# A change to a kernel

A Trainium2 kernel in raw Bass. Each change is traced through the code before it is run; then its result is given, and at the end why.

## The inputs

From the reference program:

~~~python
D_MODEL = 1024
BATCH = 1
SEQ = 128
DEPTH = 2
DEC_BATCH = 1
DEC_SEQ = 256
PAST_LEN = 128
GRID_W = 64
EPS = 1e-6
NEG_BIG = -1e30
ATTN_QBLK = 128
A_HEADS = 4
A_DIM = 32
ROPE_BASE = 10000.0
B_HEADS = 4
B_DK = 64
B_DV = 64
B_CHUNK = 32
C_HEADS = 4
C_DIM = 64
NA_WIN_H = 8
NA_WIN_W = 16
NA_QW = 16
NA_KW = NA_QW + NA_WIN_W
D_GROUPS = 4
D_GROUP_DIM = 64
A_W = A_HEADS * 2 * A_DIM
B_KW = B_HEADS * B_DK
B_VW = B_HEADS * B_DV
C_W = C_HEADS * C_DIM
D_W = D_GROUPS * D_GROUP_DIM
MIX_W = A_W + B_VW + C_W + D_W
PROJ_SPLITS = (A_W, A_W, A_W, B_KW, B_KW, B_KW, B_VW, B_VW, C_W, C_W, C_W, D_W)
PROJ_W = 3 * A_W + 3 * B_KW + 2 * B_VW + 3 * C_W + D_W
N_EXPERTS = 16
N_GROUPS = 4
TOP_K = 2
D_EXPERT = 512
kernel_name = "hybrid_dit_prefix_step"
_drawn_inputs = setup_inputs
def setup_inputs(seed: int = 0) -> dict:
    key = jax.random.key(seed)
    ks = jax.random.split(key, 26)
    f32 = jnp.float32
    nrm = lambda k, shape, s: jax.random.normal(k, shape, f32) * s
    return {
        "x_prompt": nrm(ks[0], (BATCH, SEQ, D_MODEL), 1.0),
        "x_sample": nrm(ks[1], (DEC_BATCH, DEC_SEQ, D_MODEL), 1.0),
        "cache_diff_k": nrm(ks[2], (DEC_BATCH, DEPTH, A_HEADS, PAST_LEN, 2 * A_DIM), 1.0),
        "cache_diff_v": nrm(ks[3], (DEC_BATCH, DEPTH, A_HEADS, PAST_LEN, 2 * A_DIM), 1.0),
        "cache_na_k": nrm(ks[4], (DEC_BATCH, DEPTH, C_HEADS, PAST_LEN, C_DIM), 1.0),
        "cache_na_v": nrm(ks[5], (DEC_BATCH, DEPTH, C_HEADS, PAST_LEN, C_DIM), 1.0),
        "state_hgrn": nrm(ks[6], (DEC_BATCH, DEPTH, 2, B_HEADS, B_DK, B_DV), 0.5),
        "c": nrm(ks[7], (DEC_BATCH, D_MODEL), 1.0),
        "c_ctx": nrm(ks[8], (D_MODEL,), 1.0),
        "norm1_g": 1.0 + nrm(ks[9], (DEPTH, D_MODEL), 0.05),
        "norm2_g": 1.0 + nrm(ks[10], (DEPTH, D_MODEL), 0.05),
        "ada_w": nrm(ks[11], (DEPTH, D_MODEL, 6 * D_MODEL), 0.5 * D_MODEL ** -0.5),
        "ada_b": nrm(ks[12], (DEPTH, 6 * D_MODEL), 0.02),
        "w_in": nrm(ks[13], (DEPTH, D_MODEL, PROJ_W), D_MODEL ** -0.5),
        "w_out": nrm(ks[14], (DEPTH, MIX_W, D_MODEL), MIX_W ** -0.5),
        "diff_lambda": nrm(ks[15], (DEPTH, 4, A_DIM), 0.1),
        "diff_subln_g": 1.0 + nrm(ks[16], (DEPTH, 2 * A_DIM), 0.05),
        "hgrn_lb_logits": nrm(ks[17], (DEPTH, 2, B_KW), 0.5),
        "hgrn_norm_g": 1.0 + nrm(ks[18], (DEPTH, B_DV), 0.05),
        "na_rpb": nrm(ks[19], (DEPTH, C_HEADS, 2 * NA_WIN_H - 1, 2 * NA_WIN_W - 1), 0.5),
        "router_w": nrm(ks[20], (D_MODEL, N_EXPERTS), D_MODEL ** -0.5),
        "router_b": nrm(ks[21], (N_EXPERTS,), 0.01),
        "moe_w_gate": nrm(ks[22], (DEPTH, N_EXPERTS, D_MODEL, D_EXPERT), D_MODEL ** -0.5),
        "moe_w_up": nrm(ks[23], (DEPTH, N_EXPERTS, D_MODEL, D_EXPERT), D_MODEL ** -0.5),
        "moe_w_down": nrm(ks[24], (DEPTH, N_EXPERTS, D_EXPERT, D_MODEL), D_EXPERT ** -0.5),
        "final_norm_g": 1.0 + nrm(ks[25], (D_MODEL,), 0.05),
    }
def setup_inputs(seed=0):
    import zlib
    import numpy as np
    out = dict(_drawn_inputs(seed))
    spreads = {}
    factors = {'state_hgrn': 8.0, 'hgrn_norm_g': 4.049}
    for name, (base, spread) in spreads.items():
        noise = np.random.default_rng([zlib.crc32(name.encode()), seed]).standard_normal(out[name].shape)
        drawn = base * np.exp(spread * noise) if base else spread * noise
        out[name] = __import__('jax').numpy.asarray(drawn.astype(out[name].dtype))
    for name, factor in factors.items():
        out[name] = (out[name] * factor).astype(out[name].dtype)
    return out
~~~

## The kernel

This version passes the check below. Parts that the changes do not touch are left out, as marked.

~~~python
import math
from contextlib import ExitStack
import numpy as np
import concourse.bass as bass
from concourse import mybir
F32 = mybir.dt.float32
U32 = mybir.dt.uint32
ALU = mybir.AluOpType
ACT = mybir.ActivationFunctionType
AX = mybir.AxisListType.X
P = 128
D = 1024
KC = D // P
L = 2
NT = 3
T = NT * P
H = 4
HP = 2
GRID_W = 64
EPS = 1e-6
NE = 16
FE = 512
FC = FE // P
BANKS = 8
# ... lines 25 to 27 left out
NLEV = len(LEVELS)
GRAM = NLEV + 1
DCOLS = 2 * NLEV * P + 4 * P + 2
TINY = 2.0 ** -60
RPB_H, RPB_W = 15, 31
RPER = 2 * GRID_W - 1
ADA_FIRST = [0, 1, 2, 3]
ADA_REST = list(range(4, 12))
WIN_ORDER = [2, 0, 1, 3, 4, 5]
EXP_PER_BODY = 4
# ... lines 38 to 44 left out
AHEAD = [[(l + 1, j) for j in ADA_FIRST if l + 1 < L] for l in range(L)]
# ... lines 46 to 53 left out
    for blk, slot in list(zip(PRE[l], MIX_SLOTS[l])) + [(("expert", l, q), EXPERT_SLOTS[q % SLOTS]) for q in range(3 * NE)]:
# ... lines 55 to 61 left out
ATT = [(m, t, h) for m in "AC" for t in range(NT) for h in range(H)]
# ... lines 63 to 70 left out
WO_ORDER = [0, 1, 4, 5, 6, 7, 2, 3]
AQ, AK, AV, BV, BG, CV, DU = 0, 256, 512, 768, 1024, 1280, 1536
# ... lines 73 to 76 left out
    kind = what[0]
    if kind in ("cq", "ck", "cvdu"):
# ... lines 79 to 86 left out
def attend_jobs(l, i):
    jobs = [("sc", l, i, m) for m in range(2 if ATT[i][0] == "A" else 1)] if i < len(ATT) else []
    jobs += [("pT", l, i - 2)] if 0 <= i - 2 < len(ATT) else []
    return jobs + ([("ao", l, i - 3)] if i >= 3 else [])
def layer_jobs(l):
    jobs = [("mod", 0)] if l == 0 else []
# ... lines 93 to 96 left out
    for u in range(NUNIT):
        jobs += [("kd", l, u)]
        for g in range(PER_UNIT):
# ... lines 100 to 102 left out
            for what in DENSE.get((u, g), []):
                jobs += dense_jobs(l, what)
    jobs += [("bo", l, t, h2) for t in range(NT) for h2 in range(2)]
    for i in range(PER_UNIT * NUNIT, len(ATT) + 3):
# ... lines 107 to 116 stand in the diff
    place, n, uses = {}, 0, [0] * BANKS
    for l in range(L):
        for job in layer_jobs(l):
# ... lines 120 to 123 left out
        for b, kind in enumerate(EJOBS):
# ... lines 125 to 127 left out
def hybrid_step(nc, x_prompt, x_sample, cache_diff_k, cache_diff_v, cache_na_k, cache_na_v, state_hgrn, ada_w, ada_b,
# ... lines 129 to 132 left out
    with ExitStack() as ctx:
        def sb(name, shape, dt=F32):
            return ctx.enter_context(nc.sbuf_tensor(name, shape, dt))
        def sem(name):
            return ctx.enter_context(nc.semaphore(name))
        ring = sb("ring", [P, SLOTS, BLK])
        x = sb("x", [P, NT, D])
        hT = sb("hT", [P, KC, T])
        gate = sb("gate", [P, 2, D])
        big = sb("big", [P, 7168])
        dbuf = sb("dbuf", [P, 2 * DCOLS])
        bbuf = sb("bbuf", [P, 3852])
# ... lines 145 to 148 left out
        bias = sb("bias", [P, H, 2, 4, GRID_W])
# ... lines 150 to 153 left out
        const = sb("const", [P, consts.shape[1]])
        par = sb("par", [P, params.shape[1]])
        wrt = sb("wrt", [P, KC, 2 * NE])
        rbias = sb("rbias", [P, NE])
        gsub = sb("gsub", [P, 2, L, 64])
        modv = sb("modv", [P, L, 6 * KC, 2])
# ... lines 160 to 168 left out
        def carve(buf, at, *shape):
            names = "abcde"[:len(shape)]
            v = buf[:, at:at + int(np.prod(shape))]
            if len(shape) == 1:
                return v
            return v.rearrange(f"p ({' '.join(names)}) -> p {' '.join(names)}", **dict(zip(names, shape)))
# ... lines 175 to 179 left out
        xn = carve(big, 0, NT, D)
        htok = carve(big, 0, NT, D)
# ... lines 182 to 186 left out
        def hidden_half(t, b):
            return htok[:, t, :].rearrange("p (k q a) -> p q k a", k=KC, q=KC)[:, 4 * b:4 * b + 4]
        def by_row(v):
            return v.rearrange("p (q a k) -> p q k a", q=4, k=KC)
        yr = carve(big, 0, NT, 2, D)
        junk = carve(big, 2 * NT * D, D)
# ... lines 193 to 209 left out
        mflat = mprod[:, :, :].rearrange("p a b -> p (a b)")
        diag = carve(mflat, 0, 2, 4, P)
# ... lines 212 to 218 left out
        def cst(*shape):
            v = carve(const, o[0], *shape)
            o[0] += int(np.prod(shape))
            return v
        ident = cst(P)
# ... lines 224 to 228 left out
        ones = cst(P)
        fold = cst(8)
        rank = cst(4)
# ... lines 232 to 237 stand in the diff
        par_lb = carve(par, 2 * L * KC + 48 * L, L, 4)
        par_c = carve(par, 2 * L * KC + 52 * L, KC, 2)
# ... lines 240 to 246 left out
        ss, ms, lnv, rs, nt1, nt2 = (tmp(24) for _ in range(6))
        lbt, omlb = tmp(L, 4), tmp(L, 4)
        lam = tmp(L)
        A1 = tmp(2, KC, 2)
# ... lines 251 to 260 left out
        rtr_at = [0]
        def rtr(*shape):
# ... lines 263 to 269 stand in the diff
        slotf = rtr(NT, 2)
        posn, selm = rtr(NT, NE), rtr(NT, NE)
# ... lines 272 to 278 left out
        full = [sem(f"bank{b}_filled") for b in range(BANKS)]
        free = [sem(f"bank{b}_read_out") for b in range(BANKS)]
        landed = [sem(f"slot{s}_landed") for s in range(SLOTS)]
        d_x, d_const, d_par, d_row, d_out = (sem(n) for n in ("x_landed", "consts_landed", "params_landed", "rows_landed", "outputs_stored"))
        d_st, d_y = sem("scan_states_stored"), sem("y_stored")
        d_tabs, d_nk = sem("masks_and_records_landed"), sem("new_keys_stored")
        d_skew = sem("skew_rows_written")
        d_tab, d_hrow, d_slot, d_lst = (sem(n) for n in ("table_cleared", "hidden_rows_stored", "slots_scattered", "slot_lists_landed"))
        d_yr = [sem(f"expert_rows_landed{t}") for t in range(NT)]
        d_g = [sem(f"gathered{i}") for i in range(2)]
        d_sc = [sem(f"expert_rows_stored{i}") for i in range(2)]
        s_sel, s_pay, s_ovt = (sem(n) for n in ("choices_ready", "slots_ready", "overflow_table_ready"))
        sync_passed, pool_passed = sem("sync_passed"), sem("pool_passed")
        ov = [{k: sem(f"ov{l}_{k}") for k in ("weights_landed", "tensor", "vector", "scalar", "list_landed", "gathered", "stored")} for l in range(L)]
        table = nc.dram_tensor("slot_table", (NE * T, 4), U32, kind="Internal").ap()
        hrow = nc.dram_tensor("hidden_rows", (T, D), F32, kind="Internal").ap()
        yrow = nc.dram_tensor("expert_rows", (2 * T, D), F32, kind="Internal").ap()
        skew = nc.dram_tensor("skew_rows", (L * H * RPB_H, GRID_W, RPER), F32, kind="Internal").ap()
# ... lines 297 to 307 stand in the diff
        s_x, s_rl, s_re, s_y = (sem(n) for n in ("residual_done", "logits_ready", "router_exp_ready", "result_ready"))
        def bank(job, i=0):
            b, nth = place[job]
            return b, nth + i
        def begin(pe, job, i=0):
            b, nth = bank(job, i)
            if place[job][1] > 1:
                pe.wait_ge(free[b], nth - 1)
            return ps[:, b, :]
        def ready(eng, job, i=0):
            b, nth = bank(job, i)
            eng.wait_ge(full[b], nth)
            return ps[:, b, :]
        def moved(eng, job, i=0):
            b, nth = bank(job, i)
            eng.wait_ge(free[b], nth)
        def release(eng, ins, job, i=0):
            b, nth = bank(job, i)
            ins.then_inc(free[b], 1)
            eng.wait_ge(free[b], nth)
# ... lines 328 to 333 left out
        def block_read(sp, blk):
            if blk[0] == "ada":
                sp.wait_ge(s_rows, MOD_ORDER.index(blk[1:]) + 1)
# ... lines 337 to 378 left out
        def _(sp):
            sp.dma_start(par[:, :], params).then_inc(d_par, 16)
            for l in range(L):
                for i_n, blk in enumerate(PRE[l]):
# ... lines 383 to 396 left out
                    sp.dma_start(ring[:, n, :].rearrange("p (k n) -> p k n", k=KC),
                                 src.rearrange("(k p) n -> p k n", p=P)).then_inc(landed[n], 16)
# ... lines 399 to 428 left out
        def _(pool):
            n_pool = [0]
            def step(ins):
                n_pool[0] += 1
                ins.then_inc(ch_pool, 1)
                pool.wait_ge(ch_pool, n_pool[0])
# ... lines 435 to 440 left out
            pool.dma_start(rbias[:, :], router_b.partition_broadcast(P)).then_inc(d_row, 16)
# ... lines 442 to 444 left out
            for l in range(L):
                if l:
                    moved(pool, ("ao", l - 1, len(ATT) - 1))
                for n, src in enumerate((cache_diff_k, cache_diff_v, cache_na_k, cache_na_v)):
                    pool.dma_start(cachek[:, n, :, :], src[0, l].rearrange("h p d -> p h d")).then_inc(d_cache, 16)
# ... lines 450 to 472 left out
                if l == 0:
                    pool.dma_start(skew, rpb_pad.unsqueeze(1).broadcast_to([L * H * RPB_H, GRID_W, RPER])).then_inc(d_skew, 16)
# ... lines 475 to 484 left out
                for h in range(H):
                    for qt in range(2):
                        for r2 in range(2):
                            at = ((l * H + h) * RPB_H + 7 - 2 * qt - r2) * GRID_W * RPER + GRID_W - 1
                            src = bass.AP(skew.tensor, skew.offset + at, [[RPER - 1, GRID_W], [GRID_W * RPER, 4], [1, GRID_W]])
                            pool.dma_start(bias[64 * r2:64 * r2 + 64, h, qt, :, :], src).then_inc(d_bias, 16)
                pool.wait_ge(d_const, 16)
                pool.wait_ge(d_bias, 256 * (l + 1))
                bv3 = bias[:, :, :, :, :].rearrange("p h q r c -> p (h q r) c")
                pool.tensor_tensor(bv3, bv3, namask.unsqueeze(1).broadcast_to([P, 32, GRID_W]), ALU.add).then_inc(s_bias, 1)
# ... lines 495 to 507 left out
                for n, o_ in enumerate((oA, oB)):
# ... lines 509 to 525 left out
                    ins.then_inc(s_post, 1)
# ... lines 527 to 531 left out
                        pool.indirect_dma_start(table, bass.IndirectOffsetOnAxis(slotu[:, t, k:k + 1], 0), pay[:, t, k, :],
                                                None).then_inc(d_slot, 16)
# ... lines 534 to 540 stand in the diff
                gather(1)
                for e in range(NE + 1):
# ... lines 543 to 553 left out
                with pool.If(n_ov > 0):
                    for b in range(2):
                        pool.wait_ge(d_sc[b], 16 * (NE // 2) * (l + 1))
                    with pool.Fori(0, n_ov) as r:
# ... lines 558 to 561 left out
                        pool.indirect_dma_start(xg[0:CAP, 0, :], None, hrow, bass.IndirectOffsetOnAxis(lsto[0:CAP, 0:1], 0)).then_inc(o_["gathered"], 16)
# ... lines 563 to 572 left out
            pool.wait_ge(s_x, NT * 2 * L)
            pool.dma_start(gate[:, 0, :], final_norm_g.partition_broadcast(P)).then_inc(d_fin, 16)
            pool.wait_ge(d_st, 16 * HP * 2 * L)
        @block.scalar
        def _(act):
            n_act = [0]
            def step(ins):
# ... lines 580 to 601 stand in the diff
                        p = ready(act, ("gbc", l, which, s, b))
                        release(act, act.activation(gate[:, s, b * 512:(b + 1) * 512], p, ACT.Copy), ("gbc", l, which, s, b))
            def rows_out(q, rows=rows):
                if q:
# ... lines 606 to 622 stand in the diff
            act.dma_start(x[:, 0, :], x_prompt[0]).then_inc(d_x, 16)
            act.dma_start(x[:, 1:3, :], x_sample[0].rearrange("(t p) d -> p t d", p=P)).then_inc(d_x, 16)
            act.wait_ge(d_par, 16)
            act.activation(e1, par_c, ACT.Exp, scale=-1.0).then_inc(s_expc, 1)
            for l in range(L):
# ... lines 628 to 634 stand in the diff
                    act.activation(lme, lm2, ACT.Exp).then_inc(s_lbe, 1)
                for d in range(2):
                    for hp in range(HP):
                        moved(act, ("z", l, d, hp))
                act.activation(E, Z, ACT.Exp, scale=-1.0).then_inc(s_e, 1)
                def decays(u):
                    act.wait_ge(s_diff, l * len(UNITS) + u + 1)
                    act.activation(dec[u % 2], dec[u % 2], ACT.Exp).then_inc(s_dec, 1)
# ... lines 643 to 675 left out
                def attend(i):
                    if i < len(ATT):
# ... lines 678 to 682 left out
                        if m == "C" and t:
                            act.activation(prob[:, i % 2, 0, 0:nk], prob[:, i % 2, 1, 0:nk], ACT.Exp, bias=nmx[:, i % 2, 0:1],
                                           accum_out=sums[:, i % 2, 0:1]).then_inc(s_pr, 1)
                        else:
                            scale = 32 ** -0.5 if m == "A" else 64 ** -0.5
                            for mp in range(2 if m == "A" else 1):
                                p = ready(act, ("sc", l, i, mp))
                                release(act, act.activation(prob[:, i % 2, mp, 0:nk], p[:, 0:nk], ACT.Exp, scale=scale,
                                                            bias=nmx[:, i % 2, mp:mp + 1],
                                                            accum_out=sums[:, i % 2, mp:mp + 1]), ("sc", l, i, mp))
# ... lines 693 to 695 left out
                    if i >= 3:
# ... lines 697 to 699 left out
                        if i - 3 == FIRST_C:
                            act.wait_ge(d_nk, 16 * (l + 1))
# ... lines 702 to 708 stand in the diff
                act.activation(F, F, ACT.Ln).then_inc(s_lf, 1)
                for hp in range(HP):
                    p = ready(act, ("bq", l, hp))
# ... lines 712 to 731 left out
                for t in range(NT):
                    for h2 in range(2):
                        copy_out(oB[:, t, :].rearrange("p (a b c) -> p a b c", a=HP, b=2)[:, :, h2, :], ("bo", l, t, h2),
# ... lines 735 to 741 stand in the diff
                act.wait_ge(d_st, 16 * HP * 2 * (l + 1))
# ... lines 743 to 759 stand in the diff
                def turned_out(e, at):
                    p = ready(act, ("xt1", l), e)
                    release(act, act.activation(hTg[:, at, 4:8, :].rearrange("p a b -> p (a b)"), p[:, 0:4 * CAP], ACT.Copy), ("xt1", l), e)
# ... lines 763 to 801 left out
        def _(dve):
            n_dve = [0]
            def step(ins):
# ... lines 805 to 828 stand in the diff
                out = modv[:, l, 16 * g:16 * g + 16, :].rearrange("p (b c) s -> p b c s", b=4)
                b = par_ab[:, l, 16 * g:16 * g + 16].rearrange("p (b c) -> p b c", b=4).unsqueeze(3).broadcast_to([P, 4, 4, 2])
                release(dve, dve.tensor_tensor(out, p[:, 0:32].rearrange("p (c b s) -> p b c s", b=4, s=2), b, ALU.add), ("mod", q))
# ... lines 832 to 841 stand in the diff
                a = A1[:, which, :, :]
                sc1 = modv[:, l, (1 + 3 * which) * KC:(2 + 3 * which) * KC, :]
                step(dve.tensor_scalar(a, sc1, 1.0, None, ALU.add))
# ... lines 845 to 860 stand in the diff
                dve.wait_ge(s_dec, l * len(UNITS) + u + 1)
                queries = strided(d_, P, [2 * P, NLEV], [1, P])
                step(dve.tensor_tensor(queries, queries, q0.unsqueeze(1).broadcast_to([P, NLEV, P]), ALU.mult))
# ... lines 864 to 874 left out
                dve.tensor_tensor(d_[:, at:at + P], k0, kT[:, 1, hp, t * P:(t + 1) * P], ALU.add).then_inc(s_X, 1)
# ... lines 876 to 910 left out
            step(dve.reciprocal(e1, e1))
            dve.wait_ge(d_par, 16)
# ... lines 913 to 923 stand in the diff
                    step(dve.tensor_tensor(lbe, par_lb, lbm.unsqueeze(1).broadcast_to([P, L, 4]), ALU.subtract))
                    step(dve.tensor_tensor(lamt[:, :, 0::2, :], lamt[:, :, 0::2, :], lamt[:, :, 1::2, :], ALU.mult))
# ... lines 926 to 960 left out
                def attend(i):
                    if i < len(ATT):
# ... lines 963 to 975 left out
                        else:
                            nm = 2 if m == "A" else 1
                            scale = 32 ** -0.5 if m == "A" else 64 ** -0.5
# ... lines 979 to 981 left out
                            dve.tensor_scalar(nmx[:, i % 2, 0:nm], mx[:, i % 2, 0:nm], -scale, None, ALU.mult).then_inc(s_mx, 1)
                    if 1 <= i <= len(ATT):
# ... lines 984 to 996 left out
                        else:
                            dve.reciprocal(rsum[:, j % 4, 0:1], sums[:, j % 2, 0:1]).then_inc(s_w, 1)
# ... lines 999 to 1003 left out
                def head_means(n):
                    c = slice(12 * n, 12 * n + 12)
                    dve.wait_ge(s_sq, 2 * l + n + 1)
                    step(dve.tensor_reduce(ss[:, c], squares.rearrange("p t (h c) -> p (t h) c", h=H), AX, ALU.add))
# ... lines 1008 to 1015 stand in the diff
                    exponents(dve, step, l, u)
# ... lines 1017 to 1042 left out
                p = ready(dve, ("mT", l, 2))
                release(dve, dve.tensor_copy(hT[:, 2, :], p[:, 0:T]), ("mT", l, 2))
# ... lines 1045 to 1068 stand in the diff
                dve.wait_ge(s_re, l + 1)
                step(dve.tensor_scalar(score, score, 1.0, None, ALU.add))
# ... lines 1071 to 1186 left out
                for t in range(NT):
                    dve.wait_ge(d_yr[t], 16 * (l + 1))
                    y = yr[:, t, 0, :]
                    step(dve.tensor_tensor(y, y, yr[:, t, 1, :], ALU.add))
# ... lines 1191 to 1197 stand in the diff
        def _(pe):
            def slot(l, kind, j):
                blk = (kind, l, j)
                pe.wait_ge(landed[SLOT_OF[blk]], 16 * NTH[blk])
                return ring[:, SLOT_OF[blk], :].rearrange("p (k n) -> p k n", k=KC)
            def fill(ins, job, i=0):
                ins.then_inc(full[bank(job, i)[0]], 1)
# ... lines 1205 to 1208 left out
            def mod_rows(l, j):
                w, q, b = slot(l, "ada", j).rearrange("p k n -> p (k n)"), group(l, j), j % 4
                if b == 0 and q:
                    pe.wait_ge(free[MOD_BANK], q)
                for k in range(2):
                    for n in range(4):
                        c = 32 * n
                        ins = pe.matmul(ps[c:c + 32, MOD_BANK, :], scp[:, 2 * b + k, :], w[:, 2048 * k + 512 * n:2048 * k + 512 * (n + 1)],
                                        start=(b == 0 and k == 0), stop=(b == 3 and k == 1), tile_position=(0, c))
                ins.then_inc(s_rows, 1)
# ... lines 1219 to 1225 left out
            def gate_spread(l, which):
                for n in range(4):
# ... lines 1228 to 1241 stand in the diff
                    moved(pe, ("hT", n, k))
            def by_token(l, w, job, t, c0, c1):
# ... lines 1244 to 1249 left out
            for l in range(L):
                if l == 0:
                    for j in ADA_FIRST:
                        mod_rows(0, j)
                    pe.wait_ge(d_const, 16)
# ... lines 1255 to 1314 left out
                            kw = {"tile_position": (r.start, 0)} if m == "A" else {}
# ... lines 1316 to 1417 left out
                def mixed_turned(c):
                    src = (oA, oB, oC)[c // 2]
                    transposes(("mT", l, c), [src[:, t, (c % 2) * P:(c % 2 + 1) * P] for t in range(NT)])
                def projected(b, t, p, ks):
                    w = slot(l, "wout", b)
                    for k in ks:
                        ins = pe.matmul(p, hT[:, k, t * P:(t + 1) * P], w[:, k, :], start=(k == WO_ORDER[0]), stop=(k == WO_ORDER[-1]))
                    return ins
                pe.wait_ge(s_post, 2 * l + 1)
# ... lines 1427 to 1440 left out
                pe.wait_ge(s_post, 2 * l + 2)
                for c in (2, 3):
                    mixed_turned(c)
                for c in (2, 3):
# ... lines 1445 to 1481 stand in the diff
                sel = selm.rearrange("p t e -> p (t e)")
                pe.matmul(p[:, 0:NT * NE], tri, sel, start=True, stop=False)
# ... lines 1484 to 1503 left out
                def expert(i, es, first=False, last=False, next_=True):
                    e = i * EXP_PER_BODY + es
                    def block(kind, back, kc):
                        if first or last:
                            blk = ("expert", l, queue_place(kind, e - back))
                            pe.wait_ge(landed[SLOT_OF[blk]], 16 * NTH[blk])
                        else:
                            blk = ("expert", l, 3 * (EXP_PER_BODY + es) + {"a": -1, "u": 0, "dn1": 1}[kind])
                            per_body = 3 * EXP_PER_BODY // SLOTS
                            pe.wait_ge(landed[SLOT_OF[blk]], i * (16 * per_body) + 16 * (NTH[blk] - per_body))
# ... lines 1514 to 1588 left out
def constants():
# ... lines 1590 to 1592 left out
    parts = [np.eye(P)]
# ... lines 1594 to 1610 left out
    parts.append((np.arange(P)[:, None] == (32 * (np.arange(8) // 2) + np.arange(8) % 2)[None]).astype(np.float64))
    parts.append(np.tile(np.array([4.0, 3.0, 2.0, 1.0]), (P, 1)))
# ... lines 1613 to 1618 stand in the diff
    tok, k = np.arange(T), np.arange(2)
    rec = np.zeros((T, 2, 4), np.uint32)
# ... lines 1621 to 1660 left out
~~~

## The check

Each version is built for the chip and then run in the instruction-level simulator with its race detector on. The run must end, and the outputs must be finite and agree with the reference within bounds. A version can fail by a data race, a semaphore race, a deadlock, NaN or inf, wrong values, a read of memory that it has not written, or a refusal by the build. The simulator fills memory that was never written with NaN and refuses most reads of bytes that still belong to an earlier tile.

## Change 1, to the kernel above

~~~diff
--- before.py
+++ after.py
@@ -107,10 +107,9 @@
         jobs += attend_jobs(l, i)
     jobs += [("mT", l, c) for c in (0, 1, 4, 5)] + dense_jobs(l, ("mod", 8)) + [("gbc", l, 0, s, b) for s in range(2) for b in range(2)]
     jobs += [("wo", l, 0, 0), ("wo", l, 1, 0), ("mT", l, 2), ("mT", l, 3)]
-    jobs += [("wo", l, b, t) for t in range(1, NT) for b in range(2)]
-    gbc = [("gbc", l, 1, s, b) for s in range(2) for b in range(2)]
-    hb = [("hb", l, t, b) for t in range(NT) for b in range(2)]
-    jobs += gbc + [("hT", 2 * l + 1, k) for k in range(KC)] + [("rt", l)] + hb[0:2] + [("lg", l)] + hb[2:]
+    h2, hb = ([[(kind, l, t, b) for b in range(2)] for t in range(NT)] for kind in ("h2", "hb"))
+    jobs += [("wo", l, 0, 1)] + h2[0] + [("wo", l, 1, 1)] + hb[0] + [("wo", l, 0, 2)] + h2[1] + [("wo", l, 1, 2)] + hb[1]
+    jobs += [("rt", l, 0)] + h2[2] + [("rt", l, 1), ("lg", l)] + hb[2] + [("gbc", l, 1, s, b) for s in range(2) for b in range(2)]
     jobs += [("pos", l), ("cnt", l)] + ([("mod", group(*AHEAD[l][-1]))] if AHEAD[l] else [])
     return jobs
 def place_jobs():
@@ -232,6 +231,7 @@
         tri = cst(P)
         eidx, erow, ridx = cst(NE), cst(NE), cst(MAXOV)
         fold16 = cst(NE)
+        eps = cst(1)
         assert o[0] == consts.shape[1]
         par_g1, par_g2 = carve(par, 0, L, KC), carve(par, L * KC, L, KC)
         par_ab = carve(par, 2 * L * KC, L, 48)
@@ -263,7 +263,10 @@
             v = carve(attT[:, :, :].rearrange("p a b -> p (a b)"), rtr_at[0], *shape)
             rtr_at[0] += int(np.prod(shape))
             return v
-        logT = carve(dbuf, 0, T)
+        h2T = carve(dbuf, 0, KC, T)
+        logT = carve(dbuf, KC * T, T)
+        diag2 = carve(bbuf, 0, 4, 4, P)
+        scaled = carve(bbuf, 16 * P, 512)
         logit, score, selv = rtr(NT, NE), rtr(NT, NE), rtr(NT, NE)
         eqv, oh1, oh2, rest, slotc = (rtr(NT * 4, 4) for _ in range(5))
         both, tmp3 = strided(oh1, 0, [NT * NE, 2], [NE, NT], [1, NE]), rtr(2, NT, NE)
@@ -297,11 +300,11 @@
         d_cache, d_state, d_bias, d_fin = (sem(n) for n in ("cache_landed", "state_landed", "bias_landed", "final_gain_landed"))
         ch_dve, ch_act, ch_pool = (sem(n) for n in ("vector_step", "scalar_step", "pool_step"))
         s_expc, s_sc, s_lbl, s_lbe = (sem(n) for n in ("exp_c_ready", "silu_c_ready", "init_exponents_ready", "init_exps_ready"))
-        s_ss, s_ms, s_ln, s_xn = (sem(n) for n in ("sumsq_ready", "meansq_ready", "rstd_guess_ready", "xnorm_ready"))
+        s_ss, s_xn = (sem(n) for n in ("sumsq_ready", "xnorm_ready"))
         s_mod, s_e, s_f, s_lf = (sem(n) for n in ("modulation_ready", "exp_z_ready", "forget_ready", "log_forget_ready"))
         s_q, s_diff, s_dec, s_X, s_att = (sem(n) for n in ("q_ready", "exponents_ready", "decays_ready", "operands_ready", "b_scores_ready"))
         s_rope, s_bias, s_mx, s_pr, s_w = (sem(n) for n in ("rope_done", "bias_masked", "neg_max_ready", "c_latent_probs_ready", "weights_ready"))
-        s_pss, s_pln, s_post = (sem(n) for n in ("sub_meansq_ready", "sub_rstd_guess_ready", "subnorm_ready"))
+        s_pss, s_psd, s_post = (sem(n) for n in ("sub_meansq_ready", "sub_deviations_ready", "subnorm_ready"))
         s_rows, s_half, s_up = sem("modulation_blocks_read"), sem("up_halves_copied"), sem("up_halves_added")
         s_yh = sem("result_halves_copied")
         s_diag, s_sq, s_rstd = sem("gate_diagonals_ready"), sem("head_squares_ready"), sem("head_rstd_ready")
@@ -534,7 +537,7 @@
                 pool.wait_ge(d_slot, 16 * 2 * NT * (l + 1))
                 pool.dma_start(lst[0:CAP, :, :], table.rearrange("(e s) w -> s e w", e=NE)[0:CAP]).then_inc(d_lst, 16)
                 pool.wait_ge(d_lst, 16 * (l + 1))
-                pool.wait_ge(d_hrow, 16 * (l + 1))
+                pool.wait_ge(d_hrow, 16 * NT * (l + 1))
                 def gather(e):
                     pool.indirect_dma_start(xg[0:CAP, e % 2, :], None, hrow, bass.IndirectOffsetOnAxis(lst[0:CAP, e, 0:1], 0)).then_inc(d_g[e % 2], 16)
                 gather(0)
@@ -580,22 +583,20 @@
                 n_act[0] += 1
                 ins.then_inc(ch_act, 1)
                 act.wait_ge(ch_act, n_act[0])
-            def rstd_guess(a, b, s_in, n_in, s_done):
-                act.wait_ge(s_in, n_in)
-                step(act.activation(lnv[:, a:b], ms[:, a:b], ACT.Ln))
-                act.activation(rs[:, a:b], lnv[:, a:b], ACT.Exp, scale=-0.5).then_inc(s_done, 1)
+            def squares_of(n, t):
+                if n:
+                    act.wait_ge(s_x, NT * (n - 1) + t + 1)
+                elif t == 0:
+                    act.wait_ge(d_x, 32)
+                    act.wait_ge(d_const, 16)
+                step(act.activation(junk, x[:, t, :], ACT.Square, accum_out=ss[:, t:t + 1]))
+                act.activation(rs[:, t:t + 1], ss[:, t:t + 1], ACT.Sqrt, scale=1.0 / D, bias=eps).then_inc(s_ss, 1)
             def sum_squares(n):
                 for t in range(NT):
-                    if n:
-                        act.wait_ge(s_x, NT * (n - 1) + t + 1)
-                    elif t == 0:
-                        act.wait_ge(d_x, 32)
-                    ins = act.activation(junk, x[:, t, :], ACT.Square, accum_out=ss[:, t:t + 1])
-                    if t < NT - 1:
-                        step(ins)
-                    else:
-                        ins.then_inc(s_ss, 1)
-                rstd_guess(0, NT, s_ms, n + 1, s_ln)
+                    squares_of(n, t)
+            def head_deviations(l, n):
+                act.wait_ge(s_pss, 2 * l + n + 1)
+                act.activation(rs[:, 12 * n:12 * n + 12], ms[:, 12 * n:12 * n + 12], ACT.Sqrt).then_inc(s_psd, 1)
             def gate_copy(l, which):
                 for s in range(2):
                     for b in range(2):
@@ -606,17 +607,31 @@
                     ready(act, ("mod", q - 1))
                 act.wait_ge(s_rows, 4 * (q + 1))
                 act.activation(rows, ps[:, MOD_BANK, :], ACT.Copy).then_inc(free[MOD_BANK], 1)
-            def modulate(l, which):
-                act.wait_ge(s_mod, 2 * l + which + 1)
+            def modulate(l):
+                act.wait_ge(s_mod, 2 * l + 1)
                 for k in range(1, KC, 2):
-                    job = ("hT", 2 * l + which, k)
+                    job = ("hT", 2 * l, k)
                     p = ready(act, job)
                     for s, (a, b) in enumerate(((0, P), (P, T))):
-                        ins = act.activation(hT[:, k, a:b], p[:, a:b], ACT.Identity, scale=A1[:, which, k, s:s + 1],
-                                             bias=modv[:, l, 3 * KC * which + k, s:s + 1])
+                        ins = act.activation(hT[:, k, a:b], p[:, a:b], ACT.Identity, scale=A1[:, 0, k, s:s + 1], bias=modv[:, l, k, s:s + 1])
                         if s == 0:
                             step(ins)
                     release(act, ins, job)
+            def modulate_tile(l, t):
+                act.wait_ge(s_mod, 2 * l + 2)
+                job, s = ("h2", l, t, 1), min(t, 1)
+                p = ready(act, job)
+                for n in range(4):
+                    k = 4 + n
+                    ins = act.activation(h2T[:, k, t * P:(t + 1) * P], p[:, n * P:(n + 1) * P], ACT.Identity, scale=A1[:, 1, k, s:s + 1],
+                                         bias=modv[:, l, 3 * KC + k, s:s + 1])
+                    if n < 3:
+                        step(ins)
+                release(act, ins, job)
+            def hidden_rows(l, t):
+                for b in range(2):
+                    copy_out(hidden_half(t, b), ("hb", l, t, b), src=by_row)
+                act.dma_start(hrow[t * P:(t + 1) * P], htok[:, t, :]).then_inc(d_hrow, 16)
             def copy_out(dst, job, cols=None, src=None):
                 p = ready(act, job)
                 release(act, act.activation(dst, p[:, 0:cols] if src is None else src(p), ACT.Copy), job)
@@ -628,7 +643,7 @@
                 sum_squares(2 * l)
                 if l == 0:
                     rows_out(0)
-                modulate(l, 0)
+                modulate(l)
                 if l == 0:
                     act.wait_ge(s_lbl, 1)
                     act.activation(lbe, lbe, ACT.Exp).then_inc(s_lbe, 1)
@@ -702,7 +717,7 @@
                         dst = (oA if m == "A" else oC)[:, t, 64 * h:64 * h + 64]
                         release(act, act.activation(dst, p[:, 0:64], ACT.Copy, scale=rsum[:, (i - 3) % 4, 0:1]), ("ao", l, i - 3))
                     if i == NORM_A + 1:
-                        rstd_guess(0, 12, s_pss, 2 * l + 1, s_pln)
+                        head_deviations(l, 0)
                 for t in range(NT):
                     by_tokens("aqk", 0, t)
                 act.wait_ge(s_f, l + 1)
@@ -735,7 +750,7 @@
                                  src=lambda p: p[:, 0:P].rearrange("p (a b) -> p a b", a=HP))
                 for i in range(PER_UNIT * NUNIT, len(ATT) + 3):
                     attend(i)
-                rstd_guess(12, 24, s_pss, 2 * l + 2, s_pln)
+                head_deviations(l, 1)
                 dense_out(("ada", 7))
                 for c in (1, 5):
                     copy_out(hT[:, c, :], ("mT", l, c), T)
@@ -743,17 +758,18 @@
                 gate_copy(l, 0)
                 copy_out(hT[:, 3, :], ("mT", l, 3), T)
                 act.wait_ge(d_out, 16 * 3 * (l + 1))
-                sum_squares(2 * l + 1)
-                gate_copy(l, 1)
-                modulate(l, 1)
-                for b in range(2):
-                    copy_out(hidden_half(0, b), ("hb", l, 0, b), src=by_row)
+                squares_of(2 * l + 1, 0)
+                modulate_tile(l, 0)
+                hidden_rows(l, 0)
+                squares_of(2 * l + 1, 1)
+                modulate_tile(l, 1)
+                squares_of(2 * l + 1, 2)
+                hidden_rows(l, 1)
+                modulate_tile(l, 2)
                 act.wait_ge(s_rl, l + 1)
                 act.activation(score, logit, ACT.Exp, scale=-1.0).then_inc(s_re, 1)
-                for t in range(1, NT):
-                    for b in range(2):
-                        copy_out(hidden_half(t, b), ("hb", l, t, b), src=by_row)
-                act.dma_start(hrow.rearrange("(t p) d -> p t d", p=P), htok).then_inc(d_hrow, 16)
+                hidden_rows(l, 2)
+                gate_copy(l, 1)
                 if AHEAD[l]:
                     rows_out(group(*AHEAD[l][-1]), rows2)
                 act.wait_ge(d_lst, 16 * (l + 1))
@@ -805,24 +821,18 @@
                 n_dve[0] += 1
                 ins.then_inc(ch_dve, 1)
                 dve.wait_ge(ch_dve, n_dve[0])
-            def newton(c0, c1):
+            def root(c0, c1):
                 a, r = nt1[:, c0:c1], rs[:, c0:c1]
+                step(dve.reciprocal(r, r))
                 step(dve.tensor_tensor(a, r, r, ALU.mult))
-                step(dve.tensor_tensor(a, a, ms[:, c0:c1], ALU.mult))
-                step(dve.tensor_scalar(a, a, -0.5, 1.5, ALU.mult, ALU.add))
-                step(dve.tensor_tensor(r, r, a, ALU.mult))
-            def normalize(n):
-                dve.wait_ge(s_ss, n + 1)
-                dve.tensor_scalar(ms[:, 0:NT], ss[:, 0:NT], 1.0 / D, EPS, ALU.mult, ALU.add).then_inc(s_ms, 1)
-                dve.wait_ge(s_ms, n + 1)
-                dve.wait_ge(s_ln, n + 1)
-                newton(0, NT)
-                for t in range(NT):
-                    ins = dve.tensor_scalar(xn[:, t, :], x[:, t, :], rs[:, t:t + 1], None, ALU.mult)
-                    if t < NT - 1:
-                        step(ins)
-                ins.then_inc(s_xn, 1)
-                dve.wait_ge(s_xn, n + 1)
+                step(dve.scalar_tensor_tensor(out=a, in0=a, scalar=-0.5, in1=ms[:, c0:c1], op0=ALU.mult, op1=ALU.mult))
+                step(dve.scalar_tensor_tensor(out=r, in0=a, scalar=1.5, in1=r, op0=ALU.add, op1=ALU.mult))
+            def normalize(n, t):
+                dve.wait_ge(s_ss, NT * n + t + 1)
+                step(dve.tensor_scalar(ms[:, t:t + 1], ss[:, t:t + 1], 1.0 / D, EPS, ALU.mult, ALU.add))
+                root(t, t + 1)
+                dve.tensor_scalar(xn[:, t, :], x[:, t, :], rs[:, t:t + 1], None, ALU.mult).then_inc(s_xn, 1)
+                dve.wait_ge(s_xn, NT * n + t + 1)
             def modulation(q):
                 l, g = MOD_ORDER[4 * q][0], MOD_ORDER[4 * q][1] // 4
                 p = ready(dve, ("mod", q))
@@ -832,10 +842,11 @@
             def gate_diagonals(l, which):
                 for n in range(4):
                     s, b = n // 2, n % 2
-                    if n >= 2:
+                    if n >= 2 and not which:
                         ready(dve, ("gbc", l, which, (n - 2) // 2, b))
+                    out = diag2[:, n, :, :] if which else diag[:, b, :, :]
                     g = modv[:, l, (2 + 3 * which) * KC + 4 * b:(2 + 3 * which) * KC + 4 * b + 4, s:s + 1]
-                    dve.tensor_tensor(diag[:, b, :, :], ident.unsqueeze(1).broadcast_to([P, 4, P]), g.broadcast_to([P, 4, P]),
+                    dve.tensor_tensor(out, ident.unsqueeze(1).broadcast_to([P, 4, P]), g.broadcast_to([P, 4, P]),
                                       ALU.mult).then_inc(s_diag, 1)
                 dve.wait_ge(s_diag, 8 * l + 4 * which + 4)
             def scales(l, which):
@@ -845,16 +856,35 @@
                 g = (par_g1, par_g2)[which]
                 dve.tensor_tensor(a, a, g[:, l, :].unsqueeze(2).broadcast_to([P, KC, 2]), ALU.mult).then_inc(s_mod, 1)
                 dve.wait_ge(s_mod, 2 * l + which + 1)
-            def modulate(l, which):
+            def modulate(l):
                 for k in range(0, KC, 2):
-                    job = ("hT", 2 * l + which, k)
+                    job = ("hT", 2 * l, k)
                     p = ready(dve, job)
                     for s, (a, b) in enumerate(((0, P), (P, T))):
-                        ins = dve.tensor_scalar(hT[:, k, a:b], p[:, a:b], A1[:, which, k, s:s + 1],
-                                                modv[:, l, 3 * KC * which + k, s:s + 1], ALU.mult, ALU.add)
+                        ins = dve.tensor_scalar(hT[:, k, a:b], p[:, a:b], A1[:, 0, k, s:s + 1], modv[:, l, k, s:s + 1], ALU.mult, ALU.add)
                         if s == 0:
                             step(ins)
                     release(dve, ins, job)
+            def modulate_tile(l, t):
+                job, s = ("h2", l, t, 0), min(t, 1)
+                p = ready(dve, job)
+                for k in range(4):
+                    ins = dve.tensor_scalar(h2T[:, k, t * P:(t + 1) * P], p[:, k * P:(k + 1) * P], A1[:, 1, k, s:s + 1],
+                                            modv[:, l, 3 * KC + k, s:s + 1], ALU.mult, ALU.add)
+                    if k < 3:
+                        step(ins)
+                release(dve, ins, job)
+            def gated(l, b, t):
+                job = ("wo", l, b, t)
+                p = ready(dve, job)
+                release(dve, dve.tensor_tensor(scaled, p, gate[:, min(t, 1), b * 512:(b + 1) * 512], ALU.mult), job)
+                xs = x[:, t, b * 512:(b + 1) * 512]
+                ins = dve.tensor_tensor(xs, xs, scaled, ALU.add)
+                if b == 0:
+                    step(ins)
+                else:
+                    ins.then_inc(s_x, 1)
+                    dve.wait_ge(s_x, NT * 2 * l + t + 1)
             def operands(l, u):
                 t, hp = UNITS[u]
                 d_, q0, k0 = dec[u % 2], qT[:, hp, t * P:(t + 1) * P], kT[:, 0, hp, t * P:(t + 1) * P]
@@ -913,11 +943,12 @@
             dve.tensor_tensor(scp[:, :, 0:2], par_c, e1, ALU.mult).then_inc(s_sc, 1)
             dve.wait_ge(d_const, 16)
             for l in range(L):
-                normalize(2 * l)
+                for t in range(NT):
+                    normalize(2 * l, t)
                 if l == 0:
                     modulation(0)
                 scales(l, 0)
-                modulate(l, 0)
+                modulate(l)
                 if l == 0:
                     dve.wait_ge(d_row, 16 * 5)
                     step(dve.tensor_tensor(lbm, par_lb[:, 0, :], par_lb[:, 1, :], ALU.max))
@@ -1008,8 +1039,8 @@
                     dve.tensor_scalar(ms[:, c], ss[:, c], 1.0 / 64, EPS, ALU.mult, ALU.add).then_inc(s_pss, 1)
                 def head_rstd(n):
                     dve.wait_ge(s_pss, 2 * l + n + 1)
-                    dve.wait_ge(s_pln, 2 * l + n + 1)
-                    newton(12 * n, 12 * n + 12)
+                    dve.wait_ge(s_psd, 2 * l + n + 1)
+                    root(12 * n, 12 * n + 12)
                     dve.engine_nop().then_inc(s_rstd, 1)
                 dve.wait_ge(d_tabs, 32)
                 for u in range(2):
@@ -1045,24 +1076,25 @@
                 for s in range(2):
                     for b in range(2):
                         moved(dve, ("gbc", l, 0, s, b))
-                for t in range(NT):
-                    for b in range(2):
-                        job = ("wo", l, b, t)
-                        p = ready(dve, job)
-                        release(dve, dve.tensor_tensor(mflat[:, 0:512], p, gate[:, min(t, 1), b * 512:(b + 1) * 512], ALU.mult), job)
-                        xs = x[:, t, b * 512:(b + 1) * 512]
-                        ins = dve.tensor_tensor(xs, xs, mflat[:, 0:512], ALU.add)
-                        if b == 0:
-                            step(ins)
-                    ins.then_inc(s_x, 1)
-                    dve.wait_ge(s_x, NT * 2 * l + t + 1)
-                gate_diagonals(l, 1)
+                for b in range(2):
+                    gated(l, b, 0)
                 scales(l, 1)
                 dve.wait_ge(d_out, 16 * 3 * (l + 1))
-                normalize(2 * l + 1)
-                modulate(l, 1)
-                p = ready(dve, ("rt", l))
-                release(dve, dve.tensor_copy(logT, p[:, 0:T]), ("rt", l))
+                normalize(2 * l + 1, 0)
+                gate_diagonals(l, 1)
+                gated(l, 0, 1)
+                modulate_tile(l, 0)
+                gated(l, 1, 1)
+                normalize(2 * l + 1, 1)
+                gated(l, 0, 2)
+                modulate_tile(l, 1)
+                gated(l, 1, 2)
+                normalize(2 * l + 1, 2)
+                p = ready(dve, ("rt", l, 0))
+                release(dve, dve.tensor_copy(logT[:, 0:2 * P], p[:, 0:2 * P]), ("rt", l, 0))
+                modulate_tile(l, 2)
+                p = ready(dve, ("rt", l, 1))
+                release(dve, dve.tensor_copy(logT[:, 2 * P:T], p[:, 0:P]), ("rt", l, 1))
                 p = ready(dve, ("lg", l))
                 release(dve, dve.tensor_copy(logit, p[:, 0:NT * NE].rearrange("p (t e) -> p t e", t=NT)), ("lg", l))
                 dve.engine_nop().then_inc(s_rl, 1)
@@ -1191,7 +1223,8 @@
                     step(dve.tensor_tensor(y, y, gate[:, min(t, 1), :], ALU.mult))
                     dve.tensor_tensor(x[:, t, :], x[:, t, :], y, ALU.add).then_inc(s_x, 1)
                     dve.wait_ge(s_x, NT * (2 * l + 1) + t + 1)
-            normalize(2 * L)
+            for t in range(NT):
+                normalize(2 * L, t)
             dve.wait_ge(d_fin, 16)
             dve.tensor_tensor(xn, xn, gate[:, 0, :].unsqueeze(1).broadcast_to([P, NT, D]), ALU.mult).then_inc(s_y, 1)
         @block.tensor
@@ -1228,14 +1261,15 @@
                     job = ("gbc", l, which, n // 2, n % 2)
                     p = begin(pe, job)
                     pe.wait_ge(s_diag, 8 * l + 4 * which + n + 1)
-                    fill(pe.matmul(p, ones, diag[:, n % 2, :, :].rearrange("p a b -> p (a b)"), start=True, stop=True), job)
+                    d_ = diag2[:, n, :, :] if which else diag[:, n % 2, :, :]
+                    fill(pe.matmul(p, ones, d_.rearrange("p a b -> p (a b)"), start=True, stop=True), job)
             def transposes(job, srcs):
                 p = begin(pe, job)
                 for n, s in enumerate(srcs):
                     ins = pe.transpose(p[:, n * P:(n + 1) * P], s, ident)
                 fill(ins, job)
             def hidden(n):
-                pe.wait_ge(s_xn, n + 1)
+                pe.wait_ge(s_xn, NT * (n + 1))
                 for k in range(KC):
                     transposes(("hT", n, k), [xn[:, t, k * P:(k + 1) * P] for t in range(NT)])
                 for k in range(KC):
@@ -1445,37 +1479,52 @@
                     moved(pe, ("mT", l, c))
                 for b in range(2):
                     fill(projected(b, 0, early[b], WO_ORDER[6:8]), ("wo", l, b, 0))
-                for t in range(1, NT):
+                def wout(b, t):
+                    fill(projected(b, t, begin(pe, ("wo", l, b, t)), WO_ORDER), ("wo", l, b, t))
+                def hidden_tile(t):
+                    pe.wait_ge(s_xn, NT * (2 * l + 1) + t + 1)
                     for b in range(2):
-                        fill(projected(b, t, begin(pe, ("wo", l, b, t)), WO_ORDER), ("wo", l, b, t))
+                        transposes(("h2", l, t, b), [xn[:, t, k * P:(k + 1) * P] for k in range(4 * b, 4 * b + 4)])
+                def hidden_back(t):
+                    for b in range(2):
+                        moved(pe, ("h2", l, t, b))
+                    for b in range(2):
+                        transposes(("hb", l, t, b), [h2T[:, k, t * P:(t + 1) * P] for k in range(4 * b, 4 * b + 4)])
+                def route(n, a, b):
+                    job = ("rt", l, n)
+                    p = begin(pe, job)
+                    for k in range(0, KC, 4):
+                        for g in range(4):
+                            ins = pe.matmul(p[32 * g:32 * g + 32, 0:b - a], wrt[:, k + g, :], h2T[:, k + g, a:b], start=(k == 0),
+                                            stop=(k == KC - 4), tile_position=(0, 32 * g))
+                    fill(ins, job)
+                pe.wait_ge(d_row, 16 * 5)
+                wout(0, 1)
+                hidden_tile(0)
+                wout(1, 1)
+                hidden_back(0)
+                wout(0, 2)
+                hidden_tile(1)
+                wout(1, 2)
+                hidden_back(1)
+                route(0, 0, 2 * P)
                 for blk in AHEAD[l][0:1]:
                     mod_rows(*blk)
-                gate_spread(l, 1)
-                for blk in AHEAD[l][1:2]:
-                    mod_rows(*blk)
-                hidden(2 * l + 1)
-                def hidden_back(t):
-                    for b in range(2):
-                        transposes(("hb", l, t, b), [hT[:, k, t * P:(t + 1) * P] for k in range(4 * b, 4 * b + 4)])
-                job = ("rt", l)
-                p = begin(pe, job)
-                pe.wait_ge(d_row, 16 * 5)
-                for k in range(0, KC, 4):
-                    for g in range(4):
-                        ins = pe.matmul(p[32 * g:32 * g + 32, 0:T], wrt[:, k + g, :], hT[:, k + g, :], start=(k == 0), stop=(k == KC - 4),
-                                        tile_position=(0, 32 * g))
-                fill(ins, job)
-                hidden_back(0)
+                hidden_tile(2)
+                for b in range(2):
+                    moved(pe, ("h2", l, 2, b))
+                route(1, 2 * P, T)
                 job = ("lg", l)
                 p = begin(pe, job)
-                moved(pe, ("rt", l))
+                for n in range(2):
+                    moved(pe, ("rt", l, n))
                 for t in range(NT):
                     ins = pe.matmul(p[:, t * NE:(t + 1) * NE], logT[:, t * P:(t + 1) * P], fold16, start=True, stop=True)
                 fill(ins, job)
-                for t in range(1, NT):
-                    hidden_back(t)
-                for blk in AHEAD[l][2:3]:
+                hidden_back(2)
+                for blk in AHEAD[l][1:3]:
                     mod_rows(*blk)
+                gate_spread(l, 1)
                 job = ("pos", l)
                 p = begin(pe, job)
                 pe.wait_ge(s_sel, l + 1)
@@ -1613,6 +1662,7 @@
     parts.append(np.triu(np.ones((P, P)), 1))
     parts += [np.tile(v.astype(np.float64), (P, 1)) for v in (np.arange(NE), np.arange(NE) * T, np.arange(MAXOV))]
     parts.append((np.arange(P)[:, None] % 32 == np.arange(NE)[None]).astype(np.float64))
+    parts.append(np.full((P, 1), EPS))
     return np.concatenate([p.reshape(P, -1) for p in parts], 1).astype(np.float32)
 def slot_words():
     empty = np.tile(np.array([0, NOWHERE, 0, 0], np.uint32), (P, NE * T // P))
~~~

### Trace

1. The diff, hunk by hunk.
 - `layer_jobs`: new order of `wo`, `h2`, `hb`, `rt`, `lg`, `gbc` PSUM jobs. `("hT", 2l+1, k)` disappears and `rt` is split in two.
 - Constants: `eps = cst(1)`, plus one column appended in `constants()`.
 - Carves: `h2T` at `dbuf` 0..3071, `logT` at 3072..3455, `diag2` at `bbuf` 0..2047, `scaled` at 2048..2559.
 - Semaphores: `s_ms`, `s_ln`, `s_pln` go and `s_psd` comes. `s_ss` and `s_xn` now count tiles, and `d_hrow` gets 3 DMAs per layer.
 - Scalar: `squares_of`, `head_deviations`, `modulate_tile`, `hidden_rows`, later `gate_copy(l, 1)`.
 - Vector: `root`, per-tile `normalize`, `gated`, `modulate_tile`, interleaved schedule.
 - Tensor: `wout`, `hidden_tile`, `hidden_back`, `route`, later `gate_spread(l, 1)`.

2. Constants. The carve order ends `tri`, `eidx, erow, ridx`, `fold16`, `eps`. `parts` ends triu, the three tiled rows, the `% 32` fold, then `np.full((P, 1), EPS)`. Both grow by one column, so `assert o[0] == consts.shape[1]` holds and `eps` is [P,1]. Scalar reads it first in `squares_of(0, 0)` after `act.wait_ge(d_const, 16)`. That wait comes after the `e1` activation, so the first modulation blocks on the tensor queue do not depend on it.

3. Arithmetic. `rs = Sqrt(ss/D + eps)` is the deviation. `root` inverts it, then a = r², a = -0.5·a·ms, r = (a + 1.5)·r. That is one Newton step for rsqrt(ms), the same formula as before. For heads `ms` already holds EPS, so `Sqrt` without bias is right. The Trainium skill (VectorE page) says a same-engine read-after-write is not safe without a semaphore. Every operation in `root`, and the `ms` write before it, is inside `step`. On scalar, the `Square` whose accumulator feeds `Sqrt` is inside `step` too. Closed.

4. `s_ss`. One increment per tile, in scalar order: for n=0, t=0..2 gives 1, 2, 3. For n=1, t=0 gives 4, matching `NT * n + t + 1`. For the last, n=4, t=2 gives 15. `s_xn` is the same; `hidden(n)` is for n=2l and waits `NT * (n + 1)`: 3, then 9. `hidden_tile(t)` waits `NT*(2l+1)+t+1`: 4, 5, 6, then 10, 11, 12. `s_x` from `gated` is `NT*2*l + t + 1`; `squares_of(2l+1, t)` waits `NT*2l + t + 1`. They agree. Only one engine increments each.

5. Bank order. Number the jobs from `("wo", l, 0, 1)`: 0 wo01, 1-2 h2 tile 0, 3 wo11, 4-5 hb0, 6 wo02, 7-8 h2 tile 1, 9 wo12, 10-11 hb1, 12 rt0, 13-14 h2 tile 2, 15 rt1, 16 lg, 17-18 hb2, 19-22 gbc, 23 pos. The tensor queue issues exactly this sequence: `wout(0,1)`, `hidden_tile(0)`, `wout(1,1)`, `hidden_back(0)`, ..., `route(1)`, lg, `hidden_back(2)`, `gate_spread`, pos. So per-bank counts stay monotone. The body of `place_jobs` is left out; a rotation over seven banks besides `MOD_BANK` is tried in the next step.

6. Does the interleaving deadlock?
 - Job 1 needs xn tile 0. Vector gives it after `gated(l,0,0)`, `gated(l,1,0)` and `squares_of(2l+1,0)`, none of which needs job 1.
 - Vector then takes wo01 (filled before job 1), h2 half 0, and wo11.
 - `hidden_back(0)` needs h2 halves moved by vector and scalar; scalar's `modulate_tile(l, 0)` waits `s_mod` 2l+2, given by `scales(l, 1)` earlier.
 - Scalar then needs hb0, filled before wo02, and goes on to `squares_of(2l+1,1)`, for which vector has finished `gated(l,1,1)`.
 - Job 7 reuses job 0's bank, job 9 job 2's, job 11 job 4's (released in `hidden_rows(l,0)`), job 13 job 6's, job 15 job 8's. Each release precedes, on its own engine, anything that waits for the new job.
 - Tile 2: `squares_of(2l+1,2)` follows `modulate_tile(l,1)` and waits `gated(l,1,2)`; both can run. Vector's rt0 wait is met before job 13.
 - `lg` waits for both `rt` releases; vector makes both. Scalar does `s_re` before `hidden_rows(l,2)`, so the router proceeds. Jobs 19-22 reuse banks 12-15, all released. No cycle.

7. `h2T` and `logT` in `dbuf`. Is another reader of `dec` alive? `gated(l,0,0)` waits for wo00, issued after all scan matmuls on the tensor queue, whose matmuls complete in program order. Scalar's half comes after `s_mod`, which vector raises later still. `route(0, 0, 2P)` reads tiles 0 and 1, whose `moved` waits sit in `hidden_back(0)` and `(1)`; `route(1)` has its own `moved` waits. Each output is `p[32g:32g+32]` from 32 columns of `wrt`: four quadrants, each with its own start at k=0, which fits the PSUM page's bank-by-quadrant clearing. Size: 3456 words against 2·DCOLS = 512·NLEV + 1028, so NLEV ≥ 5 is needed. `LEVELS` is left out; no printed line shows it to be smaller.

8. `diag2` and `scaled` in `bbuf`: 2560 of 3852 words, disjoint from each other. Who else uses these bytes is left out. Could a state store still read them? Scalar waits `d_st` before `gate_copy(l, 0)`, and vector waits `moved` on all four `gbc` jobs before `gated`. The attention outputs are transposed before wo00. Vector's `d_out` wait comes after the first `scaled` writes. Its printed position before the `xn` and `junk` writes points to sources in `big`, though the stores themselves are left out. `scaled` is reused only after the adding instruction's `step` or the `s_x` wait.

9. `diag2` lives until `gate_spread(l, 1)`. All four slots are distinct, so dropping the `ready` wait for `which` is sound. Tensor waits `s_diag` 8l+4+n+1. Scalar's later `rows2` write follows `gate_copy(l, 1)`, which has seen the matmuls. The `gate` overwrite follows `squares_of(2l+1,2)`, hence the last `gated`. Vector's expert multiplication by `gate` comes after `d_yr`, downstream of experts that scalar enters only after the copy.

10. `xn` and `htok` share `big` 0..3071. `hidden_rows(l, t)` overwrites tile t of `xn` after hb t is full; hb t follows the h2 transposes of tile t on the tensor queue. Other tiles of `xn` are disjoint. `junk` starts at 6144. Each `hrow` DMA follows both released copies. Pool waits `16 * NT * (l + 1)`, 48 then 96, the full total of all DMAs issued by then, so no partial count can pass it. The DMA page warns of exactly that partial case, and the total avoids it.

11. Modulation blocks. `AHEAD[l][1:3]` now stand after `hidden_back(2)`, still in ring order. `rows_out` waits for all four on scalar after `gate_copy(l, 1)`, whose matmuls need nothing from it. Closed.

12. Weighing. No fault appears in printed lines. The riskiest new access is `hidden_rows` writing `htok` over `xn` while later tiles are still being normalized; `moved(pe, ("h2", l, t, b))` ahead of the hb transposes, with scalar's `ready` on them, closes it. What remains open is the left-out use of `bbuf` and the width of `dbuf`. The forecast is that the version passes.

Verdict before the run: it passes the check (chance of passing: 77 in 100).

### Result

The version passed the check. It also gave the right result on a Trainium2 chip.

## Why change 1 passed

A near version failed with a data race:

~~~text
RaceCondition: Single-core race (core 0)
READ(const) without proper synchronization with prior op WRITE(const) that updates consts_landed to 16, but this READ only waited on consts_landed >= 0. The prior op is SDMA packets on SWDGE queue 0 (qPoolDynamic) engines 0,1,2,3,4,5,6,7,8,9,10,11,12,13,14,15 (#0 on engine 0).
Prior Instruction I-436 :  PL DMACopy out=[dt.float32@const_set:[[2148, 128], [1, 2148]]] in=[dt.float32@consts_set:[[2148, 128], [1, 2148]]] queue=qPoolDynamic mode=Copy oob_is_err=True cce_op=AluOpType.bypass single_packet=False ant_dge_precooked=False  update:S[consts_landed]+=16
[cut]
~~~

From that version to this one:

~~~diff
--- before.py
+++ after.py
@@ -589,4 +589,5 @@
                 elif t == 0:
                     act.wait_ge(d_x, 32)
+                    act.wait_ge(d_const, 16)
                 step(act.activation(junk, x[:, t, :], ACT.Square, accum_out=ss[:, t:t + 1]))
                 act.activation(rs[:, t:t + 1], ss[:, t:t + 1], ACT.Sqrt, scale=1.0 / D, bias=eps).then_inc(s_ss, 1)
~~~

The easiest place to break is scalar's first read of the new `eps` column. `bias=eps` makes the `Sqrt` in `squares_of` read the SBUF tensor `const`. A pool-queue DMA fills that tensor and raises `d_const` (`consts_landed`) by 16. In the old scalar path printed here, `Ln` and `Exp` took only immediates, so the sum of squares needed `d_x` alone.

The new `act.wait_ge(d_const, 16)` at n = 0, t = 0 precedes that `Sqrt`, and it covers every later one on the same queue.

The near version differs only by that wait. Its message gives a write of `const` by a DMA of 128 by 2148 words, updating `consts_landed` to 16, and a read that had waited only for `consts_landed >= 0`. The cut message does not name the reader; it is likely the first `Sqrt`. `act.wait_ge(d_x, 32)` covers other DMAs. The waits of vector (`dve.wait_ge(d_const, 16)`) and tensor (`pe.wait_ge(d_const, 16)`) do not hold scalar back.

The deciding rule is in the message and in the Trainium skill's DMA page: only the full completion increment shows that data has landed. This version also ran correctly on a chip; no chip run of the near version is shown.

The trace in hindsight. The forecast was right. Step 2 decided it: it named `eps` as a new scalar read and closed it with `act.wait_ge(d_const, 16)`, the very line the near version lacks. The closing step ranked `htok` over `xn` as the riskiest access instead. Only one sentence is too broad: step 3 puts the `ms` write before `root` inside `step`, which holds in `normalize`, while for the heads that write increments `s_pss` and `head_rstd` waits for it, so the access is still ordered. Steps 5 and 6 assumed a rotation over seven banks because `place_jobs` is left out. Step 7 needed NLEV of at least 5, and step 8 leaned on unseen uses of `bbuf` and guessed the store sources. The pass settles that the build, the bank order and the two buffers hold as built, without confirming the assumed rotation.

To carry over. When an activation's immediate bias or scale gives way to a column of a DMA-loaded constants tensor, check that before its first such read the reading engine's own queue waits for that DMA's full completion count, or for a later signal from an engine that did; here the waits on other engines and on `d_x` do not cover it.
